# A change to a kernel

A Trainium2 kernel in raw Bass. Each change is traced through the code before it is run; then its result is given, and at the end why.

## The inputs

From the reference program:

~~~python
D_MODEL = 1024
BATCH = 1
SEQ = 1024
DEPTH = 1
DEC_BATCH = 8
DEC_SEQ = 4
PAST_LEN = 512
PAGE_SIZE = 128
SSM_WIDTH = D_MODEL // 2
SSM_GROUP = 16
N_SSM_GROUPS = SSM_WIDTH // SSM_GROUP
SSM_STATE = 64
N_HEADS = 8
HEAD_DIM = 64
ATTN_WIDTH = N_HEADS * HEAD_DIM
N_IDX_HEADS = 8
IDX_DIM = 64
TOPK_MAX = 256
Q_BLOCK = 128
N_BUCKETS = 32
MAX_DISTANCE = 128
D_FF = 4 * D_MODEL
EPS = 1e-6
IN_SPLITS = (SSM_WIDTH, ATTN_WIDTH, ATTN_WIDTH, ATTN_WIDTH, N_IDX_HEADS * IDX_DIM, IDX_DIM, N_IDX_HEADS, D_MODEL, D_MODEL)
D_IN = SSM_WIDTH + 3 * ATTN_WIDTH + N_IDX_HEADS * IDX_DIM + IDX_DIM + N_IDX_HEADS + 2 * D_MODEL
kernel_name = 'hybrid_s5_dsa_gated_decode_step'
~~~

The reference program's inputs, by name, type and shape:

~~~text
x_prompt: float32 [1, 1024, 1024]
x_sample: float32 [8, 4, 1024]
cache_k: float32 [1, 40, 128, 8, 64]
cache_v: float32 [1, 40, 128, 8, 64]
cache_kidx: float32 [1, 40, 128, 64]
state_ssm_re: float32 [1, 8, 32, 64]
state_ssm_im: float32 [1, 8, 32, 64]
page_table: int32 [8, 4]
rel_bias: float32 [32, 8]
norm1_g: float32 [1, 1024]
w_in: float32 [1, 1024, 4680]
q_norm_g: float32 [1, 64]
k_norm_g: float32 [1, 64]
ssm_a_re: float32 [1, 32, 64]
ssm_a_im: float32 [1, 32, 64]
ssm_log_dt: float32 [1, 32]
ssm_b_re: float32 [1, 32, 64, 16]
ssm_b_im: float32 [1, 32, 64, 16]
ssm_c_re: float32 [1, 32, 16, 64]
ssm_c_im: float32 [1, 32, 16, 64]
ssm_d: float32 [1, 512]
w_glu: float32 [1, 512, 512]
w_ssm_out: float32 [1, 512, 1024]
w_attn_out: float32 [1, 512, 1024]
w_o: float32 [1, 1024, 1024]
norm2_g: float32 [1, 1024]
w_up: float32 [1, 1024, 4096]
w_down: float32 [1, 4096, 1024]
~~~

## The kernel

This version passes the check below. Parts that the changes do not touch are left out, as marked.

~~~python
import math
from contextlib import ExitStack
import numpy as np
import concourse.bass as bass
from concourse import mybir
P = 128
D = 1024
KD = D // P
SEQ = 1024
NB, NS = 8, 4
T = SEQ + NB * NS
NT = SEQ // P + 1
H, HD = 8, 64
# ... lines 14 to 16 left out
L = 8
NC = SEQ // L
UC = NC + 1 + 2 * NB
YC = NC + 1 + NB
SC = UC + 1
# ... lines 22 to 26 left out
TOPK, TOPKS = 256, LS // 4
NBUCK = 32
OFF_U, OFF_Q, OFF_K, OFF_V, OFF_QI, OFF_KI, OFF_G = 0, 512, 1024, 1536, 2048, 2560, 2632
TH = T // 3
NEG = 1e38
HIDE = 1e30
FIRST = TOPK // P
# ... lines 34 to 66 left out
def hybrid_kernel(nc, a, outs):
    (y_prompt, y_sample, nk_p, nv_p, nki_p, sre_p, sim_p, nk_s, nv_s, nki_s, sre_s, sim_s) = outs
    ctx = ExitStack()
    psum = ctx.enter_context(nc.psum_tensor("psum", [P, 8, 512], F32))
    def sem(name):
        return nc.alloc_semaphore(name=name)
# ... lines 73 to 81 left out
    def view(off, *dims):
        n = int(np.prod(dims))
        assert off + n <= WORDS
        views[0] += 1
        skip = off % 8
        x = nc.alloc_sbuf_tensor_at(f"view{views[0]}_at{off}", [P, skip + n], F32,
                                    offset=ARENA_AT + 4 * (off - skip))
        return shaped(x[:, skip:skip + n], dims)
# ... lines 90 to 100 left out
        return nc.dram_tensor(name, shape, F32, kind="Internal").ap()
# ... lines 102 to 108 left out
    def small(*dims):
        v = view(small_at[0], *dims)
        small_at[0] += int(np.prod(dims))
        assert small_at[0] <= 2200
        return v
    ident = small(P)
# ... lines 115 to 119 left out
    tri = small(P)
# ... lines 121 to 130 left out
    S = view(31896, 2, GP, SC)
# ... lines 132 to 184 left out
    VSETS = [(h, g0, min(3, GP - g0)) for g0 in range(0, GP, 3) for h in range(2)]
# ... lines 186 to 192 left out
    at = 0
# ... lines 194 to 198 left out
    def keys_of(i):
        return P * (i + 1) if i < NT - 1 else LS
# ... lines 201 to 229 left out
    UNITS = [(i, h) for i in range(FIRST, NT - 1) for h in range(H)]
    PAIRS = len(UNITS) // 2 + 1
# ... lines 232 to 247 left out
    with nc.Block() as block:
# ... lines 249 to 295 left out
        pT_done = sem("s2_pT")
# ... lines 297 to 581 left out
        def _(dve):
# ... lines 583 to 682 left out
            for k in range(1, 7):
                base = (phase[:, 0, k, :], phase[:, 1, k, :])
# ... lines 685 to 707 left out
            def wide(outr, outi, ar, ai, br, bi, t):
                link(v.tensor_tensor(outr, ar, br, ALU.mult))
                link(v.tensor_tensor(t, ai, bi, ALU.mult))
                link(v.tensor_tensor(outr, outr, t, ALU.subtract))
                link(v.tensor_tensor(outi, ar, bi, ALU.mult))
                link(v.tensor_tensor(t, ai, br, ALU.mult))
                link(v.tensor_tensor(outi, outi, t, ALU.add))
# ... lines 715 to 726 left out
            rs = NB * NS
# ... lines 728 to 763 left out
            for u, (i, h) in enumerate(UNITS):
# ... lines 765 to 767 left out
                nk_ = keys_of(i)
# ... lines 769 to 783 left out
        def _(pe):
            mm, tr = nc.tensor.matmul, nc.tensor.transpose
# ... lines 786 to 899 left out
            def prompt_units(p):
                i, h = UNITS[p]
                nk_ = keys_of(i)
# ... lines 903 to 905 left out
                for n0 in range(0, nk_, 512):
                    n1 = min(nk_, n0 + 512)
# ... lines 908 to 913 left out
            def pages_T(n):
# ... lines 915 to 920 left out
                last.then_inc(pT_done, 1)
# ... lines 922 to 984 left out
    Tb = view(36760, H, 2 * P)
    qT = view(39832, 4, T)
    kT = view(44056, 4, T)
# ... lines 988 to 996 left out
    cnt = small(NTK)
    kvec = small(NTK)
    need = small(NTK)
    allow = small(NTK)
    allow2 = small(NTK)
    nudge = small(NTK)
# ... lines 1003 to 1005 left out
    H4 = WC // HD
    msq = small(2, H4)
    tb_in = sem("tb_in")
    def mask_of(i):
        return masks[0:tw(i), sc_off[i]:sc_off[i] + keys_of(i)]
    def counting(i):
        return all_scores[0:tw(i), 0:keys_of(i)] if i >= WIDE else wide_masks[0:tw(i), 0:keys_of(i)]
    def rounds_by_v(n):
        return ALONE + max(0, (n - 1) // 2)
    def rounds_by_gate(j):
        if j < 6:
            return ALONE + 4 + (2 * j) // 3
# ... lines 1018 to 1023 stand in the diff
    QJ = [(which, c, i) for which in range(2) for c in range(2) for i in range(NT)]
    LJ = [(m, t3) for t3 in range(3) for m in range(4)]
    VA = 3
    S0 = VA
# ... lines 1028 to 1035 left out
    def k_stores(n, slot):
        return len([m for m in range(2 * NT, n) if m % 3 == slot])
    with nc.Block() as block:
# ... lines 1039 to 1051 left out
        gelu_done = sem("s3_gelu")
# ... lines 1053 to 1055 left out
        masked = sem("s3_masked")
# ... lines 1057 to 1062 left out
        bank_free = sem("s3_bank_free")
# ... lines 1064 to 1076 left out
        def _(sp):
# ... lines 1078 to 1114 left out
            for h in range(H):
                sp.dma_start(Tb[:, h, :], skew(h, P, 2 * P)).then_inc(tb_in, 16)
            sp.wait_ge(masked, 1)
# ... lines 1118 to 1136 left out
        def _(pool):
            tt = nc.gpsimd.tensor_tensor
            chain = [0]
            def link(ins):
                chain[0] += 1
                ins.then_inc(pool_chain, 1)
# ... lines 1143 to 1157 left out
            for k in range(7):
# ... lines 1159 to 1165 left out
                er, ei = (phase[:, r, k, :].unsqueeze(2).broadcast_to([P, GP, n]) for r in range(2))
                fr, fi = (turn[:, r, :, 1:lo] for r in range(2))
                t1, t2 = (x[:, 0:GP * n].rearrange("p (g c) -> p g c", c=n) for x in turn_t)
                link(tt(t1, fr, er, ALU.mult))
                link(tt(t2, fi, ei, ALU.mult))
                link(tt(turn[:, 0, :, lo + 1:2 * lo], t1, t2, ALU.subtract))
                link(tt(t1, fr, ei, ALU.mult))
                link(tt(t2, fi, er, ALU.mult))
                link(tt(turn[:, 1, :, lo + 1:2 * lo], t1, t2, ALU.add))
# ... lines 1175 to 1178 left out
            pool.memset(M, 0.0).then_inc(m_zero, 1)
            for n in range(13, len(CHUNKS)):
                split_low(pool, n)
            for z in range(2):
                pool.wait_ge(wg_hi_done, z + 1)
# ... lines 1184 to 1189 stand in the diff
            def count_until(r_end):
                while counted[0] < r_end:
                    act.wait_ge(thr_done, counted[0] + 1)
                    for i in ACT_TILES:
                        j = i - FIRST
                        nc.scalar.activation(mask_of(i), scores(i), ACT.Sign, bias=thr_f[:, j:j + 1], scale=-1.0,
                                             accum_out=cnt[:, j:j + 1]).then_inc(act_counted, 1)
# ... lines 1197 to 1205 left out
            for n, (half, g0, cnt_) in enumerate(VSETS):
                act.wait_ge(mm_done, S0 + n + 1)
                for r in range(2):
                    ins = nc.scalar.activation(S[64 * half:64 * half + 64, r, g0:g0 + cnt_, 1:SC],
                                               psum[64 * r:64 * r + 64, (S0 + n) % BANKS, 0:cnt_ * UC]
                                               .rearrange("p (g c) -> p g c", c=UC), ACT.Copy)
                ins.then_inc(out_done, 1)
            act.wait_ge(mm_done, I0 + 1)
            act.wait_ge(out_done, I0)
            for r in range(2):
                ins = nc.scalar.activation(S[:, r, :, NC + 1:NC + 1 + NB].rearrange("p g b -> p b g"),
                                           psum[:, I0 % BANKS, r * P:(r + 1) * P].rearrange("p (b g) -> p b g", g=GP), ACT.Copy)
            ins.then_inc(out_done, 1)
# ... lines 1219 to 1246 left out
            def evac_T(n):
                which, c, i = QJ[n]
                act.wait_ge(T_done, n + 1)
                nc.scalar.activation((qT, kT)[which][:, 2 * c:2 * c + 2, i * P:i * P + tw(i)],
                                     psum[:, 6 + n % 2, 0:2 * P].rearrange("p (m t) -> p m t", t=P)[:, :, 0:tw(i)],
                                     ACT.Copy, scale=1.0 if which else HD ** -0.5).then_inc(T_ev, 1)
            def high_y2(t):
                act.wait_ge(gelu_done, 8)
                nc.scalar.activation(y2_hi[t], y2[:, :, TH * t:TH * (t + 1)], ACT.Copy).then_inc(y2_hi_done, 1)
            for n, (which, c, i) in enumerate(QJ):
# ... lines 1257 to 1267 left out
                if n in (2 * NT, 2 * NT + 6):
                    for mm_ in range(n // (2 * NT + 6) * 2, n // (2 * NT + 6) * 2 + 2):
                        act.wait_ge(yt_in[mm_], 16)
                        nc.scalar.activation(y2[:, mm_, 0:SEQ].rearrange("p (c t) -> p t c", t=L), Yt[:, mm_, :, 0:NC],
                                             ACT.Gelu_apprx_tanh).then_inc(gelu_done, 1)
                        nc.scalar.activation(y2[:, mm_, SEQ:T].rearrange("p (b t) -> p t b", t=NS), Yt[:, mm_, 0:NS, NC + 1:YC],
                                             ACT.Gelu_apprx_tanh).then_inc(gelu_done, 1)
                if n in (3 * NT + 1, 3 * NT + 3):
                    z = (n - 3 * NT) // 3
                    act.wait_ge(wglu_in, 16)
                    act.wait_ge(gelu_done, 8)
# ... lines 1279 to 1294 left out
        def _(pe):
            mm, tr = nc.tensor.matmul, nc.tensor.transpose
            def bank_of(n):
                if n >= BANKS:
# ... lines 1299 to 1301 left out
                    elif p_ < L0:
                        pe.wait_ge(bank_free, p_ - Q0 + 1)
# ... lines 1304 to 1352 left out
            for s_ in range(0, len(VSETS), 2):
                _, g0, cnt_ = VSETS[s_]
                outs = [bank_of(Y0 + s_ + z) for z in range(2)]
                for q in range(cnt_):
# ... lines 1357 to 1359 left out
                    for r in range(2):
                        for z in range(2):
                            rs = slice(64 * z, 64 * z + 64)
# ... lines 1363 to 1390 left out
        def _(dve):
            v = nc.vector
            chain = [0]
            def link(ins):
                chain[0] += 1
                ins.then_inc(dve_chain, 1)
# ... lines 1397 to 1410 left out
            def count(op, of):
                for j, i in enumerate(tiles):
                    if i in of:
                        ins = v.tensor_scalar(mask_of(i), scores(i), thr_f[0:tw(i), j:j + 1], None, op, ALU.add,
                                              accum_out=cnt[0:tw(i), j:j + 1])
# ... lines 1416 to 1430 left out
            def sums(z):
                for to, of in ((tb, ta), (td, tc)):
                    for g in range(GP // 2):
                        n = GP // 2 * z + g
                        ins = v.tensor_tensor_scan(to[:, g, :], r8_p[:, n:n + 1].broadcast_to([P, NC]), of[:, g, :], 0.0,
                                                   ALU.mult, ALU.add)
                link(ins)
            def out_real(z):
                sr, _, cr, ci = frame(z)
# ... lines 1440 to 1442 left out
            def out_imaginary(z):
                _, si, cr, ci = frame(z)
# ... lines 1445 to 1492 left out
            v.memset(mark, 0.0).then_inc(masked, 1)
            def stat(n):
                r = own(QJ[n][2])
                ms = msq[r, n % 2, :]
                dve.wait_ge(sq_done, n + 1)
                if n >= 2:
                    dve.wait_ge(bank_free, n - 1)
                link(v.tensor_reduce(ms, sqb[r, n % 2, :].rearrange("p (h d) -> p h d", d=HD), AX.X, ALU.add))
                link(v.tensor_scalar(ms, ms, 1.0 / HD, EPS, ALU.mult, ALU.add))
                v.reciprocal(ms, ms).then_inc(mean_done, 1)
            def apply(n):
# ... lines 1504 to 1512 left out
                v.tensor_tensor(out, psum[r, (Q0 + n) % BANKS, 0:WC].rearrange("p (h d) -> p h d", d=HD),
                                msq[r, n % 2, :].unsqueeze(2).broadcast_to([w, H4, HD]), ALU.mult).then_inc(bank_free, 1)
                dve.wait_ge(bank_free, n + 1)
                g = (qg, kg)[which]
                v.tensor_tensor(out, out, g[r, :].unsqueeze(1).broadcast_to([w, H4, HD]), ALU.mult).then_inc(nrm_done, 1)
# ... lines 1518 to 1522 left out
            dve.wait_ge(gelu_done, 8)
# ... lines 1524 to 1526 left out
            for j, (m, t3) in enumerate(LJ):
                dve.wait_ge(sig_done, j + 1)
                cols = slice(TH * t3, TH * (t3 + 1))
                v.tensor_tensor(ys_raw[:, m, cols], y2[:, m, cols], sgl[:, j % 2, :], ALU.mult).then_inc(glu_done, 1)
    spent = [tb_in, mm_done, out_done, m_zero, m_in, uy_in, st_loaded, pool_chain, turned, scanned, *v_st, *g_st, *ys_st,
             *yt_in, gelu_done, state_T, so_done, so_st, masked, thr_done, act_counted, dve_chain, sq_done, mean_done,
             root_done, bank_free, nrm_done, T_done, T_ev, *k_st, wglu_in, wg_hi_done, wg_lo_done, y2_hi_done, y2_lo0_done, y2_lo_done,
             sig_done, glu_done]
    ya_raw = view(10648, 4, T)
# ... lines 1536 to 1542 stand in the diff
    Kp = [view(19096, NPG, AW), view(6424, NPG, AW), view(8472, NPG, AW), qT[:, :, 0:AW], view(27544, NPG, AW),
          view(21144, NPG, AW), view(19096, NPG, AW), qT[:, :, 0:AW]]
    Vp = [view(23192, NPG, AW), view(14872, NPG, AW), view(16920, NPG, AW), view(25240, NPG, AW), view(29592, NPG, AW),
# ... lines 1546 to 1590 stand in the diff
        sp.dma_start(dst, a[name].rearrange("l n r h d -> (l n) r (h d)")[bass.ds(page, 1)]
                     .rearrange("n r e -> (n r) e")).then_inc(done, 16)
    def load_new_v(sp, b):
        sp.dma_start(vnew[b % 5][0:NS, :], nv[1][NS * b:NS * (b + 1), :]).then_inc(v_in[b], 16)
    page_ids = {}
    def read_pages(sp, b):
        for j in range(NPG):
            page_ids[b, j] = page_of(sp, b, j)
    def load_keys(sp, b):
        for j in range(NPG):
            load_page(sp, Kp[b][:, j, :], "cache_k", page_ids[b, j], k_in[b])
# ... lines 1602 to 1621 stand in the diff
        pv_done = sem("s6_pv")
# ... lines 1623 to 1631 stand in the diff
                sp.dma_start(vsb[:, 4 * part:4 * part + 4], nv[0].rearrange("(j p) e -> p j e", p=P)
                             [:, 4 * part:4 * part + 4]).then_inc(done, 16)
            for b in range(4):
                for h in range(H):
                    r0 = H * NS * b + NS * h
                    sp.dma_start(TbS[r0:r0 + NS, :], skew(h, NS, P + NS)).then_inc(rest_in, 16)
            for b in range(2):
                load_new_v(sp, b)
# ... lines 1640 to 1656 stand in the diff
            pool.wait_ge(pool_done, 1)
            for m in range(4):
                for half in range(2):
                    rs, h = slice(64 * half, 64 * half + 64), 2 * m + half
# ... lines 1661 to 1894 stand in the diff
    TURNS = (0, 1, 5)
    k_smp = view(38920, 4, NB * NS)
    PTb = view(39048, NPG + 1, P)
    o_sb = view(36264, AW)
    Ps = view(49564, NG, LS)
    srs = small(NG)
    nmaxS = small(NG)
# ... lines 1902 to 1907 left out
    def load_wb(eng, m):
        for r, name in enumerate(("w_ssm_out", "w_attn_out")):
            eng.dma_start(wb[m % 2][:, r], a[name].rearrange("l (k p) e -> p (l k) e", p=P)
                          [:, :, m * P:(m + 1) * P]).then_inc(wb_in[m % 2], 16)
    def own_rows(y, g, half):
        cols = slice(SEQ + NS * BG * g, SEQ + NS * BG * (g + 1))
# ... lines 1914 to 1918 left out
    with nc.Block() as block:
# ... lines 1920 to 1923 left out
        qk_done = sem("s7_qk")
        bias_done = sem("s7_bias")
        max_done = sem("s7_max")
        exp_done = sem("s7_exp")
        recip_done = sem("s7_recip")
        pT_done = sem("s7_pT")
        pT_act = sem("s7_pT_act")
        pT_dve = sem("s7_pT_dve")
        pv_done = sem("s7_pv")
# ... lines 1933 to 1939 left out
        def _(sp):
# ... lines 1941 to 1956 left out
            sp.wait_ge(pv_done, 1)
# ... lines 1958 to 1961 left out
        def _(pe):
            mm, tr = nc.tensor.matmul, nc.tensor.transpose
# ... lines 1964 to 1972 left out
            def logits(g):
                if g:
                    pe.wait_ge(exp_done, g)
                for n0, n1 in ((0, 512), (512, LS)):
                    mm(psum[:, 2 + n0 // 512, 0:n1 - n0], eselb[0:HR, BG * g:BG * (g + 1)].rearrange("p b h t -> p (b h t)"),
                       mask_of(NT - 1)[:, n0:n1], start=True, stop=False)
                pe.wait_ge(kT_act, 2 * BG * (g + 1))
                pe.wait_ge(kT_dve, 2 * BG * (g + 1))
                for n0, n1 in ((0, 512), (512, LS)):
                    for m in range(4):
                        for b in range(BG):
                            last = mm(psum[HR * b:HR * (b + 1), 2 + n0 // 512, 0:n1 - n0], Qbd[:, BG * g + b, m, :],
                                      KTs[b][:, m, n0:n1], start=False, stop=(m == 3), tile_position=(0, HR * b))
                last.then_inc(qk_done, 1)
            def probs_T(g):
                pe.wait_ge(exp_done, g + 1)
# ... lines 1989 to 1993 left out
                tr(psum[0:NS, 3, P:2 * P], Ps[:, g, PAST:LS], ident).then_inc(pT_done, 1)
            def values(g):
                pe.wait_ge(pT_act, g + 1)
                pe.wait_ge(pT_dve, g + 1)
                if g:
                    pe.wait_ge(o_done, g)
                for b in range(BG):
                    pe.wait_ge(v_in[BG * g + b], 16 * (NPG + 1))
                for j in range(NPG):
                    for b in range(BG):
                        mm(psum[HR * b:HR * (b + 1), 7, :], PTb[:, j, HR * b:HR * (b + 1)], Vp[BG * g + b][:, j, :],
                           start=(j == 0), stop=False, tile_position=(0, HR * b))
                for b in range(BG):
                    last = mm(psum[HR * b:HR * (b + 1), 7, :], PTb[0:NS, NPG, HR * b:HR * (b + 1)],
                              vnew[(BG * g + b) % 5][0:NS, :], start=False, stop=True, tile_position=(0, HR * b))
                last.then_inc(pv_done, 1)
# ... lines 2010 to 2031 left out
        def _(dve):
            v = nc.vector
            def keys(b):
                for m in (1, 3):
                    n = 4 * b + m
                    dve.wait_ge(kT_done, n + 1)
                    if b >= BG and m == 1:
                        dve.wait_ge(qk_done, 1)
# ... lines 2040 to 2042 left out
            def row_max(g):
                dve.wait_ge(qk_done, g + 1)
                x = psum[:, 2:4, :].rearrange("p a b -> p (a b)")
                v.tensor_tensor(x[:, PAST - P:LS], x[:, PAST - P:LS], TbS, ALU.add).then_inc(bias_done, 1)
                dve.wait_ge(bias_done, g + 1)
                v.tensor_reduce(nmaxS[:, g:g + 1], x[:, 0:LS], AX.X, ALU.max, negate=True).then_inc(max_done, 1)
            def inverse(g):
                dve.wait_ge(exp_done, g + 1)
                v.reciprocal(srs[:, g:g + 1], srs[:, g:g + 1]).then_inc(recip_done, 1)
            def probs(g):
                dve.wait_ge(pT_done, g + 1)
                if g:
                    dve.wait_ge(pv_done, g)
                v.tensor_copy(PTb[0:NS, NPG, :], psum[0:NS, 3, P:2 * P]).then_inc(pT_dve, 1)
            def outputs(g):
                dve.wait_ge(pv_done, g + 1)
                dve.wait_ge(recip_done, g + 1)
# ... lines 2060 to 2062 left out
            def low(g):
                dve.wait_ge(hi_done, g + 1)
                for half in range(2):
                    ins = v.tensor_tensor(own_rows(yaT[1], g, half), diagonal(half), f32(own_rows(yaT[0], g, half)),
                                          ALU.subtract)
                ins.then_inc(lo_done, 1)
# ... lines 2069 to 2087 left out
        def _(act):
# ... lines 2089 to 2095 left out
            def exps(g):
                act.wait_ge(max_done, g + 1)
                nc.scalar.activation(Ps[:, g, :], psum[:, 2:4, :].rearrange("p a b -> p (a b)")[:, 0:LS], ACT.Exp,
                                     bias=nmaxS[:, g:g + 1], accum_out=srs[:, g:g + 1]).then_inc(exp_done, 1)
# ... lines 2100 to 2105 left out
            def high(g):
                act.wait_ge(oT_done, g + 1)
                for half in range(2):
                    ins = nc.scalar.activation(own_rows(yaT[0], g, half), diagonal(half), ACT.Copy)
# ... lines 2110 to 2132 left out
        def _(pool):
# ... lines 2134 to 2231 left out
    def mixing_vector(dve):
        v = nc.vector
        for n, (m, t3) in enumerate(MJ):
# ... lines 2235 to 2237 left out
            for r in range(2):
                if n >= 2:
                    dve.wait_ge(mix_done, n - 1)
                ins = v.tensor_tensor(prod[:, n % 2, r, :], psum[:, 2 * (n % 4) + r, 0:TH], gates[:, m % 2, r, cols],
# ... lines 2242 to 2247 left out
    TQ, TF = T // 4, T // 2
# ... lines 2249 to 2252 left out
    rs = view(46472, T)
# ... lines 2254 to 2257 left out
    XG = NT // 3 * P
# ... lines 2259 to 2262 left out
    PROD = {1: (A11, B11, X), 2: (A12, B21, X), 3: (S4, B22, W), 4: (A22, T4, Z),
# ... lines 2264 to 2277 left out
    UJ = list(EJ)
# ... lines 2279 to 2350 left out
    BLOCKS = ((CA[X], 0, 0), (CA[Z], 1, 0), (c22, 1, 1), (CA[W], 0, 1))
# ... lines 2352 to 2355 left out
        _, e, s = BLOCKS[b]
# ... lines 2357 to 2423 left out
        y_done = sem("s9_y")
# ... lines 2425 to 3324 left out
~~~

## The check

Each version is built for the chip and then run in the instruction-level simulator with its race detector on. The run must end, and the outputs must be finite and agree with the reference within bounds. A version can fail by a data race, a semaphore race, a deadlock, NaN or inf, wrong values, a read of memory that it has not written, or a refusal by the build. The simulator fills memory that was never written with NaN and refuses most reads of bytes that still belong to an earlier tile. The race detector takes semaphore waits and drains, with what follows from them, as order. Queue order serves between TensorE's matmuls and transposes, except in the row-tile case below; on another engine it does not order a compute instruction's write after an earlier compute instruction's read, whatever the distance. It also counts as data races, when nothing orders them, two engines on one PSUM bank and 32-partition quadrant, reads included; two matmuls from different row tiles of one tiling mode into one bank and quadrant; and two Pool instructions in which different Q7 cores both read or both write the same 16 partitions, the cores being counted from each operand's start partition. A wait on an engine's compute instruction covers its earlier compute instructions. Most reads of SBUF or PSUM bytes last written under another tensor's name are refused, padding included.

## Change 1, to the kernel above

~~~diff
--- before.py
+++ after.py
@@ -1018,6 +1018,42 @@
         if j < 27:
             return SCAN_AT + (j - 6) // 2
         return min(32, SCAN_AT + 10 + (4 * (j - 27)) // 5)
+    TILES = (3, 0, 1, 2, 4, 5, 6, 7)
+    STEPS = []
+    for i in TILES:
+        per = 4 if i < 2 else 2 if i < 4 else 1
+        STEPS += [(i, tuple(range(m, m + per))) for m in range(0, 4, per)]
+    ROWS = [(s, i, m, hh) for s, (i, ms) in enumerate(STEPS) for m in ms for hh in range(2)]
+    MASKED = [n for n, (_, i, _, _) in enumerate(ROWS) if i >= FIRST]
+    EARLY_MASKS = 4
+    head_mask = [view(o, SEQ) for o in (38808, 49564)]
+    max_done = sem("s6_max")
+    hmask_done = sem("s6_hmask")
+    far_done = sem("s6_far")
+    tri_done = sem("s6_tri")
+    def mask_place(n):
+        _, i, m, hh = ROWS[n]
+        return (hh, 512 * (m % 2) if i < 4 else 0, keys_of(i))
+    def head_mask_of(n):
+        hh, at, nk_ = mask_place(n)
+        return head_mask[hh][:, at:at + nk_]
+    def new_far(n):
+        _, i, m, _ = ROWS[n]
+        return m < (2 if i < 4 else 1)
+    def make_mask(pool, n):
+        _, i, m, hh = ROWS[n]
+        far = keys_of(i) - 2 * P
+        h0, a0, n0 = mask_place(n)
+        for x in MASKED[::-1]:
+            h1, a1, n1 = mask_place(x)
+            if x < n and h1 == h0 and a1 < a0 + n0 and a0 < a1 + n1:
+                pool.wait_ge(max_done, x + 1)
+                break
+        if new_far(n):
+            nc.gpsimd.tensor_copy(head_mask_of(n)[:, 0:far], mask_of(i)[:, 0:far]).then_inc(far_done, 1)
+            pool.wait_ge(far_done, len([x for x in MASKED if x <= n and new_far(x)]))
+        nc.gpsimd.tensor_tensor(head_mask_of(n)[:, far:far + 2 * P], mask_of(i)[:, far:far + 2 * P],
+                                Tb[:, 2 * m + hh, :], ALU.add).then_inc(hmask_done, 1)
     def skew(h, rows_, cols):
         return bass.AP(tensor=bias_dram.tensor, offset=h * P * 3 * P + P - 1, ap=[[3 * P - 1, rows_], [1, cols]])
     GJ = [(c, m, t3) for c in range(8) for m in range(2) for t3 in range(3)]
@@ -1184,6 +1220,14 @@
                 tt(wglu_lo[:, 2 * z:2 * z + 2], wglu[:, 2 * z:2 * z + 2], f32(wglu_hi[z]), ALU.subtract).then_inc(wg_lo_done, 1)
             pool.wait_ge(y2_hi_done, 1)
             tt(y2_lo[0], y2[:, :, 0:TH], f32(y2_hi[0]), ALU.subtract).then_inc(y2_lo0_done, 1)
+            pool.wait_ge(tb_in, 16 * H)
+            for h in range(H):
+                tt(Tb[:, h, P:2 * P], Tb[:, h, P:2 * P], tri, ALU.add).then_inc(tri_done, 1)
+            pool.wait_ge(tri_done, H)
+            pool.wait_ge(masked, 1)
+            pool.wait_ge(gelu_done, 8)
+            for n in MASKED[:EARLY_MASKS]:
+                make_mask(pool, n)
         @block.scalar
         def _(act):
             counted = [ALONE]
@@ -1536,7 +1580,7 @@
     yaT = (view_r("ya_hi", 14872, 4, T), view_r("ya_lo", 10648, 4, T))
     vsb = view(27544, NT - 1, AW)
     vnew = [view(31640 + AW * b, AW) for b in range(5)]
-    Pb = view(34712, 2, SEQ)
+    Pb = [view(o, 2 * SEQ) for o in (16920, 34712)]
     PTs = [view(o + 512 * n, 4, P) for o in (32664, 21144) for n in range(4)]
     inv_b = [view(o, H, HD) for o in (25240, 25752)]
     inv_T = [view(o, 4, P) for o in (26264, 26776)]
@@ -1546,45 +1590,68 @@
           qT[:, :, AW:2 * AW], view(21144, NPG, AW), view(27544, NPG, AW)]
     Qbd = view(48280, NB, 4, H * NS)
     TbS = view(49304, P + NS)
-    head_mask = [view(o, SEQ) for o in (38808, 49564)]
     eselb = view(49436, P).bitcast(BF16).rearrange("p (b h t) -> p b h t", h=H, t=NS)
     rsum = small(NT - 1, H)
-    nmax = small(2)
-    nmax2 = small(2, 2)
+    nmax = small(2, 8)
     k_in = [sem(f"k_in{q}") for q in range(NB)]
     v_in = [sem(f"v_in{q}") for q in range(NB)]
-    PAIRS = [(i, m) for i in range(NT - 1) for m in range(4)]
-    NPAIR = len(PAIRS)
-    WIDE_ROWS = 4
-    U_WIDE = 4 * WIDE_ROWS
+    NSTEP = len(STEPS)
     ON_ACT, ON_DVE = 0, 1
+    rows_of = [[n for n, row in enumerate(ROWS) if row[0] == s] for s in range(NSTEP)]
     groups = []
-    p_groups = []
+    step_groups = []
     inv_group = {}
-    for u, (i, m) in enumerate(PAIRS):
-        p_groups.append([])
-        for hh in range(2):
-            for b0 in range(0, i + 1, 4):
-                eng = hh if i < WIDE_ROWS else (ON_ACT if b0 else ON_DVE)
-                p_groups[u].append(len(groups))
-                groups.append((u, hh, b0, min(4, i + 1 - b0), eng))
-        if i and m == (1 if i < WIDE_ROWS else 0):
-            inv_group[i - 1] = len(groups)
-            groups.append((u, 0, -1, 4, ON_ACT))
-    inv_group[NT - 2] = len(groups)
-    groups.append((NPAIR, 0, -1, 4, ON_ACT))
+    for s, (i, ms) in enumerate(STEPS):
+        turns = [(n, b) for n in rows_of[s] for b in range(i + 1)]
+        quads = [turns[x:x + 4] for x in range(0, len(turns), 4)]
+        step_groups.append([])
+        for q, quad in enumerate(quads):
+            step_groups[s].append(len(groups))
+            groups.append((s, quad, ON_ACT if q < (len(quads) + 1) // 2 else ON_DVE))
+        if ms[-1] == 3:
+            inv_group[i] = len(groups)
+            groups.append((s, None, ON_ACT))
+    LATE = len(step_groups[0])
     def turn_bank(g):
-        return 4 + g % 2 if groups[g][0] < U_WIDE else 6
+        return g if g < LATE else 4 + (g - LATE) % 3
     def taken(g, eng):
-        return len([n for n in range(g + 1) if groups[n][4] == eng])
+        return len([n for n in range(g + 1) if groups[n][2] == eng])
     def slot(g):
-        return len([n for n in range(g) if groups[n][2] >= 0])
+        return len([n for n in range(g) if groups[n][1]])
     def in_slot(n):
-        return [g for g in range(len(groups)) if groups[g][2] >= 0][n]
-    def last_of(u, hh):
-        return [g for g in p_groups[u] if groups[g][1] == hh][-1]
-    def values_bank(i):
-        return 6 + i % 2 if i < WIDE_ROWS else 7
+        return [g for g in range(len(groups)) if groups[g][1]][n]
+    def place_of(n, b):
+        return [(g, groups[g][1].index((n, b))) for g in step_groups[ROWS[n][0]] if (n, b) in groups[g][1]][0]
+    def tile_ends(s):
+        return 0 <= s < NSTEP and STEPS[s][1][-1] == 3
+    def order_of(i):
+        return TILES.index(i)
+    def banks_of(n):
+        s, i, m, hh = ROWS[n]
+        ms = STEPS[s][1]
+        nk_ = keys_of(i)
+        base = 4 if s == 1 else 0
+        if nk_ > 512:
+            return base + 2 * hh, 0
+        per = 512 // nk_
+        each = (len(ms) + per - 1) // per
+        return base + each * hh + ms.index(m) // per, ms.index(m) % per * nk_
+    def held_banks(n):
+        b0 = banks_of(n)[0]
+        return set(range(b0, b0 + (keys_of(ROWS[n][1]) + 511) // 512))
+    def row_of(n):
+        nk_ = keys_of(ROWS[n][1])
+        b0, at = banks_of(n)
+        return psum[:, b0:b0 + (nk_ + 511) // 512, :].rearrange("p a b -> p (a b)")[:, at:at + nk_]
+    def p_of(n):
+        s, i, _, _ = ROWS[n]
+        nk_ = keys_of(i)
+        r = n - rows_of[s][0]
+        return Pb[s % 2][:, r * nk_:(r + 1) * nk_]
+    def nmax_of(n):
+        s = ROWS[n][0]
+        r = n - rows_of[s][0]
+        return nmax[:, s % 2, r:r + 1]
     def page_of(sp, b, j):
         return sp.value_load(pt[0:1, b * NPG + j:b * NPG + j + 1], min_val=0, max_val=n_phys - 1)
     def load_page(sp, dst, name, page, done):
@@ -1602,20 +1669,11 @@
     def load_values(sp, b):
         for j in range(NPG):
             load_page(sp, Vp[b][:, j, :], "cache_v", page_ids[b, j], v_in[b])
-    def row_bank(u, hh):
-        if u < U_WIDE:
-            return 2 * (u % 2) + hh
-        return 2 * ((2 * (u - U_WIDE) + hh) % 3)
-    def row_of(u, hh):
-        nk_ = keys_of(PAIRS[u][0])
-        b0 = row_bank(u, hh)
-        return psum[:, b0:b0 + (nk_ + 511) // 512, :].rearrange("p a b -> p (a b)")[:, 0:nk_]
     with nc.Block() as block:
         first_in = sem("s6_first_in")
         rest_in = sem("s6_rest_in")
         pool_done = sem("s6_pool")
         qk_done = sem("s6_qk")
-        max_done = sem("s6_max")
         exp_done = sem("s6_exp")
         pT_done = sem("s6_pT")
         out_of = [sem("s6_out_act"), sem("s6_out_dve")]
@@ -1623,9 +1681,6 @@
         recip_done = sem("s6_recip")
         inv_done = sem("s6_inv")
         y_done = sem("s6_y")
-        hmask_done = sem("s6_hmask")
-        far_done = sem("s6_far")
-        tri_done = sem("s6_tri")
         @block.sync
         def _(sp):
             for part, done in ((0, first_in), (1, rest_in)):
@@ -1640,17 +1695,19 @@
             for b in range(3):
                 read_pages(sp, b)
                 load_keys(sp, b)
-                load_values(sp, b)
+                if b < 2:
+                    load_values(sp, b)
             for b in range(3, NB):
                 read_pages(sp, b)
-            sp.wait_ge(qk_done, 2 * U_WIDE)
+            sp.wait_ge(qk_done, 2 * 4 * 4)
             load_keys(sp, 3)
+            sp.wait_ge(pT_done, step_groups[NSTEP - 2][-1] + 1)
+            load_values(sp, 2)
             sp.wait_ge(rest_in, 16 * (4 * H + 1))
         @block.gpsimd
         def _(pool):
-            pool.wait_ge(tb_in, 16 * H)
-            for h in range(H):
-                nc.gpsimd.tensor_tensor(Tb[:, h, P:2 * P], Tb[:, h, P:2 * P], tri, ALU.add).then_inc(tri_done, 1)
+            for n in MASKED[EARLY_MASKS:8]:
+                make_mask(pool, n)
             pool.memset(Qbd, 0.0).then_inc(pool_done, 1)
             pool.tensor_copy(eselb[0:NB * NS], hideb[0:NB * NS, 0:NB * NS].rearrange("p (b t) -> p b t", t=NS)
                              .unsqueeze(2).broadcast_to([NB * NS, NB, H, NS]))
@@ -1661,234 +1718,174 @@
                     pool.tensor_copy(Qbd[rs, :, m, NS * h:NS * (h + 1)],
                                      qT[rs, m, SEQ:T].rearrange("p (b t) -> p b t", t=NS)).then_inc(pool_done, 1)
             pool.wait_ge(pool_done, 9)
-            for u in range(4 * FIRST, NPAIR):
-                i, m = PAIRS[u]
-                far = keys_of(i) - 2 * P
-                for hh in range(2):
-                    if u > 4 * FIRST:
-                        pool.wait_ge(max_done, 2 * (u - 1) + hh + 1)
-                    if m == 0:
-                        pool.tensor_copy(head_mask[hh][:, 0:far], mask_of(i)[:, 0:far]).then_inc(far_done, 1)
-                        pool.wait_ge(far_done, 2 * (i - FIRST) + hh + 1)
-                    nc.gpsimd.tensor_tensor(head_mask[hh][:, far:far + 2 * P], mask_of(i)[:, far:far + 2 * P],
-                                            Tb[:, 2 * m + hh, :], ALU.add).then_inc(hmask_done, 1)
+            for n in MASKED[8:]:
+                make_mask(pool, n)
         @block.tensor
         def _(pe):
             mm, tr = nc.tensor.matmul, nc.tensor.transpose
-            def rows_free(u):
-                if u > U_WIDE:
-                    pe.wait_ge(exp_done, 2 * u - 1)
-                elif u == U_WIDE:
-                    pe.wait_ge(exp_done, 2 * u)
-                elif u >= 2:
-                    pe.wait_ge(exp_done, 2 * u - 2)
-                if u == U_WIDE + 1:
-                    for eng in (ON_ACT, ON_DVE):
-                        last_g = [g for g in p_groups[U_WIDE - 1] if groups[g][4] == eng][-1]
-                        pe.wait_ge(out_of[eng], taken(last_g, eng))
-            def products(u, n0, last_span):
-                i, m = PAIRS[u]
-                n1 = min(keys_of(i), n0 + 512)
-                for hh in range(2):
-                    rs = slice(64 * hh, 64 * hh + 64)
-                    ins = mm(psum[:, row_bank(u, hh) + n0 // 512, 0:n1 - n0], qT[rs, m, i * P:(i + 1) * P], kT[rs, m, n0:n1],
-                             start=True, stop=True)
-                    if last_span:
-                        ins.then_inc(qk_done, 1)
-            def logits(u):
-                i = PAIRS[u][0]
-                rows_free(u)
-                spans = list(range(0, keys_of(i), 512))[::-1]
-                for n0 in spans:
-                    products(u, n0, n0 == 0)
+            def row_free(n):
+                s = ROWS[n][0]
+                if s < 2:
+                    return
+                if s in (2, 3):
+                    for g in step_groups[0]:
+                        if turn_bank(g) in held_banks(n):
+                            pe.wait_ge(out_of[groups[g][2]], taken(g, groups[g][2]))
+                if s > 2:
+                    pe.wait_ge(max_done, 1 + max(x for x in range(rows_of[s][0]) if held_banks(x) & held_banks(n)))
+            def logits(s):
+                i, ms = STEPS[s]
+                nk_ = keys_of(i)
+                for k, m in enumerate(ms):
+                    for n0 in list(range(0, nk_, 512))[::-1]:
+                        n1 = min(nk_, n0 + 512)
+                        for hh in range(2):
+                            n = rows_of[s][2 * k + hh]
+                            row_free(n)
+                            rs = slice(64 * hh, 64 * hh + 64)
+                            ins = mm(row_of(n)[:, n0:n1], qT[rs, m, i * P:(i + 1) * P], kT[rs, m, n0:n1], start=True, stop=True)
+                            if n0 == 0:
+                                ins.then_inc(qk_done, 1)
             def bank_free(g):
-                before = g - 1 if turn_bank(g) == 6 else g - 2
-                if before >= 0 and turn_bank(before) == turn_bank(g):
-                    eng = groups[before][4]
-                    pe.wait_ge(out_of[eng], taken(before, eng))
-                elif turn_bank(g) == 6:
-                    pe.wait_ge(y_done, WIDE_ROWS - 1)
-            def turn_p(u, n):
-                g = p_groups[u][n]
-                _, hh, b0, cnt_, _ = groups[g]
-                pe.wait_ge(exp_done, 2 * u + hh + 1)
-                bank_free(g)
-                for b in range(cnt_):
-                    last = tr(psum[:, turn_bank(g), b * P:(b + 1) * P], Pb[:, hh, (b0 + b) * P:(b0 + b + 1) * P], ident)
-                last.then_inc(pT_done, 1)
-            def values(u, j0, j1):
-                i, m = PAIRS[u]
-                if j0 == 0:
-                    if u == 0:
-                        pe.wait_ge(first_in, 16)
-                    if (i, m) == (4, 0):
-                        pe.wait_ge(rest_in, 16 * (4 * H + 1))
-                    if m == 0 and i >= 2:
-                        pe.wait_ge(y_done, i - 1 if i < WIDE_ROWS else i)
-                    for eng in (ON_ACT, ON_DVE):
-                        last_g = [g for g in p_groups[u] if groups[g][4] == eng][-1]
-                        pe.wait_ge(out_of[eng], taken(last_g, eng))
-                for j in range(j0, j1):
-                    for hh in range(2):
-                        h = 2 * m + hh
-                        g = [g for g in p_groups[u] if groups[g][1] == hh][j // 4]
-                        last = mm(psum[64 * hh:64 * hh + 64, values_bank(i), m * P:(m + 1) * P],
-                                  vsb[:, j, h * HD:(h + 1) * HD], PTs[slot(g) % 8][:, j % 4, :],
-                                  start=(j == 0), stop=(j == i))
-                if j1 == i + 1:
-                    last.then_inc(pv_done, 1)
+                if turn_bank(g) >= 4 and g - 3 >= LATE:
+                    eng = groups[g - 3][2]
+                    pe.wait_ge(out_of[eng], taken(g - 3, eng))
+            def turn_p(s):
+                for g in step_groups[s]:
+                    quad = groups[g][1]
+                    bank_free(g)
+                    for x, (n, b) in enumerate(quad):
+                        pe.wait_ge(exp_done, n + 1)
+                        last = tr(psum[:, turn_bank(g), x * P:(x + 1) * P], p_of(n)[:, b * P:(b + 1) * P], ident)
+                    last.then_inc(pT_done, 1)
+            def values(s):
+                i, ms = STEPS[s]
+                if s == 0:
+                    pe.wait_ge(first_in, 16)
+                    pe.wait_ge(max_done, rows_of[1][-1] + 1)
+                if (i, ms[0]) == (4, 0):
+                    pe.wait_ge(rest_in, 16 * (4 * H + 1))
+                if ms[0] == 0 and s:
+                    pe.wait_ge(y_done, order_of(i))
+                for eng in (ON_ACT, ON_DVE):
+                    pe.wait_ge(out_of[eng], taken([g for g in step_groups[s] if groups[g][2] == eng][-1], eng))
+                for k, m in enumerate(ms):
+                    for j in range(i + 1):
+                        for hh in range(2):
+                            h = 2 * m + hh
+                            g, x = place_of(rows_of[s][2 * k + hh], j)
+                            last = mm(psum[64 * hh:64 * hh + 64, 7, m * P:(m + 1) * P], vsb[:, j, h * HD:(h + 1) * HD],
+                                      PTs[slot(g) % 8][:, x, :], start=(j == 0), stop=(j == i))
+                last.then_inc(pv_done, 1)
             def inverses(i):
                 g = inv_group[i]
                 bank_free(g)
-                pe.wait_ge(inv_done, i + 1)
-                x = inv_b[i % 2].rearrange("p h d -> p (h d)")
+                pe.wait_ge(inv_done, order_of(i) + 1)
+                x = inv_b[order_of(i) % 2].rearrange("p h d -> p (h d)")
                 for m in range(4):
                     last = tr(psum[:, turn_bank(g), m * P:(m + 1) * P], x[:, m * P:(m + 1) * P], ident)
                 last.then_inc(pT_done, 1)
-            def narrow(u):
-                i, m = PAIRS[u]
-                logits(u + 1)
-                turn_p(u, 0)
-                turn_p(u, 1)
-                if m == 1 and i:
-                    inverses(i - 1)
-                if u:
-                    values(u - 1, 0, PAIRS[u - 1][0] + 1)
-            def wide(u):
-                i, m = PAIRS[u]
-                blocks = PAIRS[u - 1][0] + 1
-                c1 = blocks // 2
-                c2 = blocks - 1 if m == 0 else blocks
-                if u + 1 < NPAIR:
-                    rows_free(u + 1)
-                    products(u + 1, 512, False)
-                turn_p(u, 0)
-                if u + 1 < NPAIR:
-                    products(u + 1, 0, True)
-                turn_p(u, 1)
-                values(u - 1, 0, c1)
-                turn_p(u, 2)
-                values(u - 1, c1, c2)
-                turn_p(u, 3)
-                if m == 0:
-                    values(u - 1, c2, blocks)
-                    inverses(i - 1)
             logits(0)
-            for u in range(U_WIDE):
-                narrow(u)
-            for u in range(U_WIDE, NPAIR):
-                wide(u)
-            inverses(NT - 2)
-            values(NPAIR - 1, 0, NT - 1)
+            logits(1)
+            turn_p(0)
+            for s in range(1, NSTEP):
+                if s + 1 < NSTEP:
+                    logits(s + 1)
+                values(s - 1)
+                turn_p(s)
+                if tile_ends(s):
+                    inverses(STEPS[s][0])
+            values(NSTEP - 1)
         @block.vector
         def _(dve):
             v = nc.vector
-            def row_max(u, hh):
-                i, m = PAIRS[u]
+            def row_max(n):
+                s, i, m, hh = ROWS[n]
                 nk_ = keys_of(i)
-                n = 2 * u + hh
-                nmax = nmax2[:, u % 2, hh:hh + 1]
-                dve.wait_ge(qk_done, n + 1)
-                x = row_of(u, hh)
-                if u >= 2:
-                    dve.wait_ge(exp_done, n - 3)
+                dve.wait_ge(qk_done, 1 + max(x for x in rows_of[s] if held_banks(x) & held_banks(n)))
+                if s >= 2:
+                    dve.wait_ge(pT_done, step_groups[s - 2][-1] + 1)
                 if i < FIRST:
-                    dve.wait_ge(tri_done, min(H, 2 * m + hh + 1) if i == 0 else H)
+                    dve.wait_ge(tri_done, H)
                     added = Tb[:, 2 * m + hh, 2 * P - nk_:2 * P]
                 else:
-                    dve.wait_ge(hmask_done, n - 8 * FIRST + 1)
-                    added = head_mask[hh][:, 0:nk_]
-                v.tensor_tensor_reduce(out=x, in0=x, in1=added, scale=-1.0, scalar=3e38, op0=ALU.add,
-                                       op1=ALU.min, accum_out=nmax).then_inc(max_done, 1)
-            def evac(u, n):
-                g = p_groups[u][n]
+                    dve.wait_ge(hmask_done, MASKED.index(n) + 1)
+                    added = head_mask_of(n)
+                v.tensor_tensor_reduce(out=p_of(n), in0=row_of(n), in1=added, scale=-1.0, scalar=3e38, op0=ALU.add,
+                                       op1=ALU.min, accum_out=nmax_of(n)).then_inc(max_done, 1)
+            def evac(g):
                 dve.wait_ge(pT_done, g + 1)
                 if slot(g) >= 8:
                     dve.wait_ge(pv_done, groups[in_slot(slot(g) - 8)][0] + 1)
-                w = groups[g][3]
+                w = len(groups[g][1])
                 v.tensor_copy(PTs[slot(g) % 8][:, 0:w, :],
                               psum[:, turn_bank(g), 0:w * P].rearrange("p (b t) -> p b t", t=P)).then_inc(out_of[ON_DVE], 1)
             def invert(i):
-                dve.wait_ge(exp_done, H * (i + 1))
+                k = order_of(i)
+                dve.wait_ge(exp_done, max(n for n, row in enumerate(ROWS) if row[1] == i) + 1)
                 v.reciprocal(rsum[:, i, :], rsum[:, i, :]).then_inc(recip_done, 1)
-                dve.wait_ge(recip_done, i + 1)
-                if i >= 2:
-                    dve.wait_ge(pT_done, inv_group[i - 2] + 1)
-                v.tensor_copy(inv_b[i % 2], rsum[:, i, :].unsqueeze(2).broadcast_to([P, H, HD])).then_inc(inv_done, 1)
+                dve.wait_ge(recip_done, k + 1)
+                if k >= 2:
+                    dve.wait_ge(pT_done, inv_group[TILES[k - 2]] + 1)
+                v.tensor_copy(inv_b[k % 2], rsum[:, i, :].unsqueeze(2).broadcast_to([P, H, HD])).then_inc(inv_done, 1)
             def finish(i):
-                dve.wait_ge(pv_done, 4 * (i + 1))
+                dve.wait_ge(pv_done, max(s for s, step in enumerate(STEPS) if step[0] == i) + 1)
                 dve.wait_ge(out_of[ON_ACT], taken(inv_group[i], ON_ACT))
-                v.tensor_tensor(ya_raw[:, :, i * P:(i + 1) * P], psum[:, values_bank(i), :].rearrange("p (m t) -> p m t", t=P),
-                                inv_T[i % 2], ALU.mult).then_inc(y_done, 1)
-            dve.wait_ge(tb_in, 16 * H)
-            row_max(0, 0)
-            row_max(0, 1)
-            for u, (i, m) in enumerate(PAIRS[:U_WIDE]):
-                row_max(u + 1, 0)
-                row_max(u + 1, 1)
-                if m == 0 and i:
-                    invert(i - 1)
-                evac(u, 1)
-                if m == 2 and i:
-                    finish(i - 1)
-            invert(WIDE_ROWS - 1)
-            for u in range(U_WIDE, NPAIR):
-                i, m = PAIRS[u]
-                evac(u, 0)
-                if m == 1:
-                    finish(i - 1)
-                if u + 1 < NPAIR:
-                    row_max(u + 1, 0)
-                evac(u, 2)
-                if u + 1 < NPAIR:
-                    row_max(u + 1, 1)
-                if m == 3:
-                    invert(i)
-            finish(NT - 2)
+                v.tensor_tensor(ya_raw[:, :, i * P:(i + 1) * P], psum[:, 7, :].rearrange("p (m t) -> p m t", t=P),
+                                inv_T[order_of(i) % 2], ALU.mult).then_inc(y_done, 1)
+            for n in rows_of[0] + rows_of[1]:
+                row_max(n)
+            for s in range(NSTEP):
+                if s:
+                    ahead = rows_of[s + 1] if s + 1 < NSTEP else []
+                    for n in ahead[:1]:
+                        row_max(n)
+                    if tile_ends(s):
+                        invert(STEPS[s][0])
+                    for n in ahead[1:]:
+                        row_max(n)
+                    if tile_ends(s - 1):
+                        finish(STEPS[s - 1][0])
+                for g in step_groups[s]:
+                    if groups[g][2] == ON_DVE:
+                        evac(g)
+            finish(TILES[-1])
         @block.scalar
         def _(act):
-            def evac(u, n):
-                g = p_groups[u][n]
+            def evac(g):
                 act.wait_ge(pT_done, g + 1)
                 if slot(g) >= 8:
                     act.wait_ge(pv_done, groups[in_slot(slot(g) - 8)][0] + 1)
-                w = groups[g][3] * P
+                w = len(groups[g][1]) * P
                 nc.scalar.activation(PTs[slot(g) % 8].rearrange("p b t -> p (b t)")[:, 0:w], psum[:, turn_bank(g), 0:w],
                                      ACT.Copy).then_inc(out_of[ON_ACT], 1)
             def take_inverses(i):
                 g = inv_group[i]
+                k = order_of(i)
                 act.wait_ge(pT_done, g + 1)
-                if i >= 2:
-                    act.wait_ge(y_done, i - 1)
-                nc.scalar.activation(inv_T[i % 2].rearrange("p m t -> p (m t)"), psum[:, turn_bank(g), :],
+                if k >= 2:
+                    act.wait_ge(y_done, k - 1)
+                nc.scalar.activation(inv_T[k % 2].rearrange("p m t -> p (m t)"), psum[:, turn_bank(g), :],
                                      ACT.Copy).then_inc(out_of[ON_ACT], 1)
-            def exps(u, hh):
-                i, m = PAIRS[u]
-                act.wait_ge(max_done, 2 * u + hh + 1)
-                if u:
-                    act.wait_ge(pT_done, last_of(u - 1, hh) + 1)
-                nc.scalar.activation(Pb[:, hh, 0:keys_of(i)], row_of(u, hh), ACT.Exp, bias=nmax2[:, u % 2, hh:hh + 1],
-                                     scale=-1.0,
+            def exps(n):
+                _, i, m, hh = ROWS[n]
+                act.wait_ge(max_done, n + 1)
+                nc.scalar.activation(p_of(n), p_of(n), ACT.Exp, bias=nmax_of(n), scale=-1.0,
                                      accum_out=rsum[:, i, 2 * m + hh:2 * m + hh + 1]).then_inc(exp_done, 1)
-            exps(0, 0)
-            exps(0, 1)
-            for u, (i, m) in enumerate(PAIRS[:U_WIDE]):
-                evac(u, 0)
-                if m == 1 and i:
-                    take_inverses(i - 1)
-                exps(u + 1, 0)
-                exps(u + 1, 1)
-            for u in range(U_WIDE, NPAIR):
-                i, m = PAIRS[u]
-                if u > U_WIDE:
-                    exps(u, 1)
-                evac(u, 1)
-                if u + 1 < NPAIR:
-                    exps(u + 1, 0)
-                evac(u, 3)
-                if m == 0:
-                    take_inverses(i - 1)
-            take_inverses(NT - 2)
+            for n in rows_of[0]:
+                exps(n)
+            for s in range(NSTEP):
+                ahead = rows_of[s + 1] if s + 1 < NSTEP else []
+                early = len(ahead) // 2 if s else 0
+                for n in ahead[:early]:
+                    exps(n)
+                for g in step_groups[s]:
+                    if groups[g][2] == ON_ACT and groups[g][1]:
+                        evac(g)
+                for n in ahead[early:]:
+                    exps(n)
+                if tile_ends(s):
+                    take_inverses(STEPS[s][0])
     spent += [v8_st, *w_raw_in, w_hi_done, w_lo_done, uc_in, first_in, rest_in, pool_done, qk_done, max_done, exp_done, pT_done, *out_of, pv_done, recip_done,
               inv_done, y_done, hmask_done, far_done, tri_done]
     KTs = [view(o, 4, LS) for o in (34200, 36856, 46120, 44056)]
~~~

### Trace

1. Hunks in order.
 - Hunk 1 adds TILES, STEPS, ROWS, MASKED and `make_mask`, moves `head_mask` (38808, 49564) up, and allocates `max_done`, `hmask_done`, `far_done`, `tri_done` earlier.
 - Hunk 2 makes the Pool queue of the earlier block add `tri` to Tb and make the first four masks.
 - Hunk 3 makes Pb two views of 2*SEQ words, at 16920 and 34712.
 - Hunk 4 replaces pair groups by step groups, with new `turn_bank`, `banks_of`, `row_of`, `p_of`, `nmax_of`.
 - Hunk 5 drops `row_bank`, the old `row_of` and the later allocation of `max_done`; the next drops those of `hmask_done`, `far_done` and `tri_done`.
 - The SP hunk delays `load_values(sp, 2)` behind `pT_done`.
 - The Pool hunk splits mask making around the Qbd work.
 - The last hunk rewrites the PE, DVE and ACT schedules.

2. Steps and rows. Tile 3 gives s0=(3,(0,1)) and s1=(3,(2,3)). Tile 0 is s2, tile 1 is s3, tile 2 is s4 and s5, and tiles 4 to 7 take four steps each, s6 to s21. NSTEP is 22. Rows 0 to 3 belong to s0: n0=(m0,hh0), n1=(m0,hh1), n2=(m1,hh0), n3=(m1,hh1). Rows 4 to 7 are s1, 8 to 15 s2, 16 to 23 s3, 24 to 31 tile 2, and 32 to 63 the rest.

3. Masks. Could a mask be overwritten before its reader has finished? For n=4 (m2, hh0, at 0) the latest overlapping row is n0, so Pool waits `max_done` 1. For n=24 it is n4, a wait for 5. For n=32 the span 0..640 meets n30 at 512, a wait for 31. DVE issues `row_max` in row order, so a later count covers earlier rows. The far part is rewritten for m<2 when i<4 and for m=0 otherwise; n4 reuses the far part of n0, which has the same tile. `hmask_done` rises in MASKED order, and `row_max` waits `MASKED.index(n) + 1`. These counts agree.

4. Early Pool work. Tb is read after `tb_in` 16*H. The masks are read after `masked` 1, and the `tri` sums come before `tri_done` H is met. What occupies 49564 in the earlier block is in omitted lines; `pool.wait_ge(gelu_done, 8)` guards part of it, and nothing printed contradicts the placement.

5. Pb at 16920 spans 16920..18968, which is also Vp[2]. Can the page load hit live P rows? s20 uses Pb[0] and s21 uses Pb[1]. SP waits `pT_done` for the last group of step NSTEP-2 = 20, so every transpose that reads Pb[0] has completed. That wait closes the overlap.

6. Logit banks. For s0, nk_=512, so `per` = 1, `each` = (2+1-1)//1 = 2 and base 0. Then `base + each * hh + ms.index(m) // per` puts n0 in bank 0, n1 in bank 2, n2 in bank 1 and n3 in bank 3. For s1 with base 4 the rows n4 to n7 take banks 4, 6, 5, 7. All eight banks are in use after `logits(0)` and `logits(1)`. The two hh row tiles of a step stay in different banks.

7. Transposes of s0. `turns` lists 4 rows of 4 blocks, so quad 0 holds n0, quad 1 holds n1, quad 2 holds n2 and quad 3 holds n3. LATE is 4, and `return g if g < LATE` gives banks 0, 1, 2, 3. `bank_free(g)` does nothing for these, because `turn_bank(g) >= 4` is false. The only waits are `pe.wait_ge(exp_done, n + 1)` on the rows being transposed.
 - Group 0 reads n0 and writes bank 0, which held n0. `exp_done` 1 follows `max_done` 1, so its reader is finished.
 - Group 1 reads n1 and writes bank 1. Bank 1 holds the logits of n2, not n1.

8. Does anything order `row_max(2)` before group 1? PE waits `exp_done` 2. ACT's `exps(1)` waits `max_done` 2, which covers `row_max(0)` and `row_max(1)` only. `row_max(2)` is the instruction that raises `max_done` to 3, and it reads `row_of(2)`, all 512 columns of bank 1 on 128 partitions. PE's preceding code is `logits(0)`, `logits(1)` and group 0; `row_free` returns at once for s<2, and group 0 waits only `exp_done` 1. The `max_done` wait in `values(0)` comes after `turn_p(0)`. DVE cannot be held the other way either: `row_max(2)` waits `qk_done` 3, which the logits already raised, and `hmask_done` 3, made by Pool. No edge joins the two.

9. Timing. Once `row_max(1)` ends, DVE may start `row_max(2)` while ACT runs `exps(1)` on 512 elements. PE may write bank 1 as soon as that exp ends. The Trainium skill's PSUM page states that a TensorE write and a VectorE read on one bank and quadrant at once raise a collision error, and that colliding reads return wrong data. The checker also counts such an unordered pair as a race whatever the actual timing. Even without an overlap in time, n2's logits could be replaced by the transposed P of n1.

10. Groups 2 and 3. Group 2 reads n2 and writes bank 2, which held n1; `exp_done` 3 covers `row_max(1)`. Group 3 writes bank 3 with n3 after `exp_done` 4. These two are ordered, so only the swap of banks 1 and 2 between row order and group order leaves a hole.

11. Later banks. s2 puts hh0 in bank 0 and hh1 in bank 1; `row_free` waits `out_of` of groups 0 and 1. s3 uses banks 0 to 3 and waits all four groups plus the latest overlapping `max_done`. Turn banks 4 to 6 start with group 4, in `turn_p(1)`, which follows `values(0)` and its wait `max_done` 8; so s1's logits in banks 4 to 7 have been read. From group 7 on, `bank_free` waits the group three earlier. Bank 7 is reused after `y_done`.

12. Progress and operands. DVE issues the s0 and s1 maxima first; masks 4 to 7 need only the maxima of rows 0 to 3. ACT evacuates s0's groups 0 and 1 before the s1 exps, and eight PTs slots cover that start. No cycle appears there. `tensor_tensor_reduce` has one PSUM input, one SBUF input and an SBUF output, and the exp runs in place on `p_of(n)`, so no PSUM rule is broken there.

13. Weighing. The unordered pair in step 8 exists on every schedule: PE's transposes of group 1 into bank 1 against DVE's `row_max(2)` reading bank 1. Corrupted logits would be only its consequence, and no build refusal or earlier fault is seen. The forecast is a data race on a PSUM bank early in the attention block.

Verdict before the run: it fails with a data race (chance of passing: 4 in 100).

### Result

The version failed with a data race.

~~~text
PsumBankConflict: PSUM bank conflict (core 0): PE WRITE(psum) and the earlier DVE READ(psum) both use PSUM bank 1, partitions 0-31, and nothing orders them: the earlier instruction is DVE instruction #823 and engine PE is only synchronized with DVE instructions through #822.
Prior Instruction I-10000 : DVE TENSOR_TENSOR_REDUCE_ADD_MIN wait:S[s6_hmask]>=3 out=[dt.float32@view117_at16920_8181_set+1024:[[2048, 128], [1, 512]], dt.float32@view148_at1990_8212_set+8:[[22, 128], [1, 1]]] in=[dt.float32@psum_set+512:[[4096, 128], [1, 512]], dt.float32@view108_at38808_3188_set+512:[[1024, 128], [1, 512]], 300000000000000000000000000000000000000, -1] isa_opcode=174 verify=True op_name=TENSOR_TENSOR_REDUCE_ADD_MIN rd1_en=True subdim=0 shape=CustomDveShape.TTSS imm2=0.0 row=1 perf_max=0 stateful=False 
Current Instruction I-8780 :  PE Matmult wait:S[s6_exp]>=2 out=[dt.float32@psum_set+512:[[4096, 128], [1, 128]]] in=[dt.float32@view1_at0_49_set:[[128, 128], [1, 128]], dt.float32@view117_at16920_8181_set+512:[[2048, 128], [1, 128]]] start_tensor_calc=True stop_tensor_calc=True is_transpose=True tile_size=(128, 128) tile_position=(0, 0) 
~~~

## Trying a fix

Steps 7 and 8 found it: group 1's transpose (PE, `s6_exp` >= 2) writes bank 1, `psum_set+512`, while `row_max(2)` (DVE #823, `s6_hmask` >= 3) reads it, with only #822 covered. Each group needs its own row's bank, which adds no wait.

~~~diff
--- before.py
+++ after.py
@@ -1614,5 +1614,5 @@
     LATE = len(step_groups[0])
     def turn_bank(g):
-        return g if g < LATE else 4 + (g - LATE) % 3
+        return banks_of(groups[g][1][0][0])[0] if g < LATE else 4 + (g - LATE) % 3
     def taken(g, eng):
         return len([n for n in range(g + 1) if groups[n][2] == eng])
~~~

Groups 0 to 3 now use banks 0, 2, 1, 3, whose rows have been read before their exps. `row_free` looks the bank up, so step 2 waits for groups 0 and 2. DVE evacuates group 2 after rows 0 to 7, which need nothing from step 2, so no cycle forms. The same banks serve evacuation. The remaining risk is a later fault that the first one hid in the long new schedule. Chance of passing: 84 in 100.

The patched version passed the check.

The run confirms that the bank choice cures the fault: each step 0 group lands where its own row lay, and the simulator finds nothing behind it. The patched version was not run on a chip. No part of the change is lost, but step 2's writes to bank 1 now wait for DVE's evacuation of group 2, not ACT's of group 1. A `max_done` 3 wait before group 1 would likewise order the pair, so giving every group its own row's bank is one cure and not a need: groups 0, 2 and 3 were already ordered.

## Why change 1 failed

Two engines on one PSUM bank and quadrant need an order between them, reads included; the check's text says so, and so does the Trainium skill's PSUM page. A wait for the row being transposed protects the destination only if it also covers the last reader of the row that lay there: that same row, or an earlier one, as for group 2 in step 10.

Before the change the narrow pairs kept logits in banks 0 to 3 and turned P in 4 and 5, and the wide pairs turned it in bank 6, outside their rows' banks.

A chip would be exposed too: a collision raises an error and spoils the read, and row 2's logits can be overwritten before they are read (not run).

The trace in hindsight. The forecast was right. Steps 6 to 8 decided it and hold: the bank arithmetic, the group order and the missing wait for `row_max(2)`. Step 4 rested on left-out lines for what lies at 49564. The pass of the patched version shows no fault in the simulator in what steps 3, 5 and 11 examined; it settles nothing about the chip.

To carry over. When a PSUM bank is reused in place for transposed rows, tabulate row to bank beside group to bank for the first step, and check that the writer's wait covers the last reader of that very bank, not just of the row being transposed.
